# A change to a kernel

A Trainium2 kernel in Tile for eight cores. Each change is traced through the code before it is run; then its result is given, and at the end why.

## The inputs

From the reference program:

~~~python
D_MODEL = 1024
BATCH = 1
SEQ = 2048
DEPTH = 1
CHUNK = 64
NORM_EPS = 1e-6
L2_EPS = 1e-6
CONV_WIDTH = D_MODEL // 2
CONV_K = 3
HGRN_HEADS = 4
HGRN_DK = 128
HGRN_DV = 128
HGRN_WIDTH = HGRN_HEADS * HGRN_DK
GDN_QK_HEADS = 4
GDN_V_HEADS = 8
GDN_DK = 128
GDN_DV = 128
GDN_CONV_K = 4
GDN_QK_WIDTH = GDN_QK_HEADS * GDN_DK
GDN_V_WIDTH = GDN_V_HEADS * GDN_DV
N_BRANCHES = 3
IN_SPLITS = (CONV_WIDTH, CONV_WIDTH, CONV_WIDTH, CONV_WIDTH,
             HGRN_WIDTH, HGRN_WIDTH, HGRN_HEADS * HGRN_DV, HGRN_HEADS * HGRN_DV,
             GDN_QK_WIDTH, GDN_QK_WIDTH, GDN_V_WIDTH, GDN_V_HEADS, GDN_V_HEADS, GDN_V_WIDTH,
             N_BRANCHES * D_MODEL)
IN_COLS = sum(IN_SPLITS)
MIN_F = 1e-30
kernel_name = "hybrid_conv_hgrn2_gdn_gated_merge"
_drawn_inputs = setup_float32
def setup_float32(seed: int = 0) -> dict:
    key = jax.random.key(0)
    ks = jax.random.split(key, 16)
    f32 = jnp.float32
    nrm = lambda k, shape, scale: jax.random.normal(k, shape, f32) * scale
    dt = jnp.exp(jax.random.uniform(ks[7], (DEPTH, GDN_V_HEADS), f32, np.log(1e-3), np.log(1e-1)))
    return {
        "x": nrm(ks[0], (BATCH, SEQ, D_MODEL), 1.0),
        "norm_w": 1.0 + nrm(ks[1], (DEPTH, D_MODEL), 0.02),
        "w_in": nrm(ks[2], (DEPTH, D_MODEL, IN_COLS), D_MODEL ** -0.5),
        "b_gate": nrm(ks[3], (DEPTH, N_BRANCHES * D_MODEL), 0.1),
        "conv_a": nrm(ks[4], (DEPTH, CONV_K, CONV_WIDTH), CONV_K ** -0.5),
        "conv_c": nrm(ks[5], (DEPTH, GDN_CONV_K, 2 * GDN_QK_WIDTH + GDN_V_WIDTH), GDN_CONV_K ** -0.5),
        "a_log": jnp.log(jax.random.uniform(ks[6], (DEPTH, GDN_V_HEADS), f32, 1.0, 16.0)),
        "dt_bias": dt + jnp.log(-jnp.expm1(-dt)),
        "lower_bounds": nrm(ks[8], (DEPTH, HGRN_WIDTH), 0.5),
        "hgrn_norm_w": 1.0 + nrm(ks[9], (DEPTH, HGRN_DV), 0.02),
        "gdn_norm_w": 1.0 + nrm(ks[10], (DEPTH, GDN_DV), 0.02),
        "w_out_a": nrm(ks[11], (DEPTH, CONV_WIDTH, D_MODEL), CONV_WIDTH ** -0.5),
        "w_out_b": nrm(ks[12], (DEPTH, HGRN_HEADS * HGRN_DV, D_MODEL), (HGRN_HEADS * HGRN_DV) ** -0.5),
        "w_out_c": nrm(ks[13], (DEPTH, GDN_V_WIDTH, D_MODEL), GDN_V_WIDTH ** -0.5),
        "w_o": nrm(ks[14], (DEPTH, D_MODEL, D_MODEL), D_MODEL ** -0.5),
        "final_norm_w": 1.0 + nrm(ks[15], (D_MODEL,), 0.02),
    }
def setup_float32(seed=0):
    import zlib
    import numpy as np
    out = dict(_drawn_inputs(seed))
    spreads = {}
    factors = {'norm_w': 3.089,
     'b_gate': 3.016,
     'hgrn_norm_w': 8.0,
     'gdn_norm_w': 8.0,
     'final_norm_w': 2.861}
    for name, (base, spread) in spreads.items():
        noise = np.random.default_rng([zlib.crc32(name.encode()), seed]).standard_normal(out[name].shape)
        drawn = base * np.exp(spread * noise) if base else spread * noise
        out[name] = __import__('jax').numpy.asarray(drawn.astype(out[name].dtype))
    for name, factor in factors.items():
        out[name] = (out[name] * factor).astype(out[name].dtype)
    return out
def setup_inputs():
    return {k: jnp.asarray(v).astype(jnp.bfloat16) for k, v in setup_float32(0).items()}
~~~

## The kernel

This version passes the check below. Parts that the changes do not touch are left out, as marked.

~~~python
import numpy as np
import ml_dtypes
import concourse.bass as bass
import concourse.tile as tile
from concourse import mybir
from concourse.kernels.custom_comms.mesh import tile_mesh_alltoall_device
from concourse.libnrt import PhysicalAddress, get_dma_mask_from_physical, logical_to_physical_core_id
F32 = mybir.dt.float32
BF = mybir.dt.bfloat16
U16 = mybir.dt.uint16
AF = mybir.ActivationFunctionType
OP = mybir.AluOpType
GROUPS = [list(range(8))]
NT = 256
W = NT + 4
KB = 8
EPS = 1e-6
LN_MIN_F = float(np.log(1e-30))
SC = 128.0 ** -0.5
A_B, A_C, A_X, A_Z = 0, 512, 1024, 1536
B_Q, B_F, B_I, B_Z = 2048, 2560, 3072, 3584
C_Q, C_K, C_V, C_BA, C_Z, GATE = 4096, 4608, 5120, 6144, 6160, 7184
V_NORM, V_GATE, V_CA, V_CC, V_HN, V_GN, V_ROWS = 0, 8, 32, 44, 108, 109, 110
def input_shard_spec():
    return {}
def _consts():
    bf = ml_dtypes.bfloat16
    i = np.arange(128)
    eye = np.eye(128, dtype=np.float32)
    lv, hm = [], []
# ... lines 31 to 33 left out
        same = (i[:, None] // (2 * b)) == blk[None, :]
# ... lines 35 to 39 left out
        same = (i[:, None] // (2 * b)) == blk[None, :]
# ... lines 41 to 43 left out
    m1 = (pairs & (i[:, None] > i[None, :])).astype(np.float32)
# ... lines 45 to 56 left out
    selg = np.zeros((128, 8, 128))
# ... lines 58 to 65 left out
    at = 0
# ... lines 67 to 72 left out
    reset = np.ones((128, 1024), np.float32); reset[:, ::128] = 0.0
# ... lines 74 to 77 left out
    reset = reset.astype(bf)
    cf = np.concatenate([eye, np.pad(rows, ((0, 112), (0, 0)))], 1).astype(np.float32)
    flag = np.ones((8, 4, 1), np.float32); flag[0] = 0
    return eye.astype(bf), cb, off, shapes, hmask, reset, cf, flag
def kernel(tc, ins, outs):
# ... lines 83 to 86 left out
    hm_d = nc.inline_tensor(hm_np, name="k_hm")
    rs_d = nc.inline_tensor(reset_np, name="k_rs")
# ... lines 89 to 94 left out
    with ExitStack() as es:
        es.enter_context(nc.allow_low_precision(reason="bf16 operands, fp32 accumulation"))
        keep = es.enter_context(tc.sbuf_pool(name="keep", bufs=1))
        slabs = es.enter_context(tc.sbuf_pool(name="slabs", bufs=4))
        rot = es.enter_context(tc.sbuf_pool(name="rot", bufs=14))
        rot2 = es.enter_context(tc.sbuf_pool(name="rot2", bufs=6))
        tmp = es.enter_context(tc.sbuf_pool(name="tmp", bufs=2))
        mid_es = es.enter_context(ExitStack())
        keepa = mid_es.enter_context(tc.sbuf_pool(name="keepa", bufs=1))
        pp = es.enter_context(tc.psum_pool(name="pp", bufs=3))
        ps = es.enter_context(tc.psum_pool(name="ps", bufs=4))
        pt = es.enter_context(tc.psum_pool(name="pt", bufs=1))
        def K(shape, dt=BF, name=None):
            return keep.tile(shape, dt, name=name)
        def KA(shape, dt=BF, name=None):
            return keepa.tile(shape, dt, name=name)
        def M4(shape, dt=BF):
            return rot.tile(shape, dt, name="m4")
        def M2(shape, dt=BF):
            return rot2.tile(shape, dt, name="m2")
        def ROW(shape, dt=F32):
            return rot2.tile(shape, dt, name="m2")
        act.preload_act_table_set("exp_and_others")
        ident = K([128, 128], BF, "ident")[:]
        act.dma_start(out=ident, in_=id_d[:, :])
        vrow = K([V_ROWS, 128], BF, "vrow")
        for at, nm, n in ((V_NORM, "norm_w", 8), (V_GATE, "b_gate", 24)):
# ... lines 122 to 131 left out
        nc.sync.dma_start(out=xh[:], in_=x_d[0, bass.ds(((pid + 7) % 8) * 256 + 252, 4), :])
        nc.sync.dma_start(out=fl[:], in_=fl_d[bass.ds(pid, 1), :, :].rearrange("a p f -> (a p) f"))
        rb = K([16, 2], BF, "rb")
        dve.memset(rb[:], 0.0)
        nc.gpsimd.dma_start(out=rb[8:16, 0:1], in_=ins["dt_bias"][0, :].rearrange("(p o) -> p o", o=1))
        nc.gpsimd.dma_start(out=rb[8:16, 1:2], in_=ins["a_log"][0, :].rearrange("(p o) -> p o", o=1))
        wba = K([128, KB, 16], BF, "wba")
        nc.gpsimd.dma_start(out=wba[:], in_=w_d[0, :, C_BA:C_BA + 16].rearrange("(k p) c -> p k c", p=128))
        cf = K([128, cf_np.shape[1]], F32, "cf")
        nc.gpsimd.dma_start(out=cf[:], in_=cf_d[:, :])
        def slab(col, n=512):
            t = slabs.tile([128, KB, 512], BF, name="slab")
            nc.sync.dma_start(out=t[:, :, 0:n], in_=w_d[0, :, col:col + n].rearrange("(k p) c -> p k c", p=128))
            return t
        pre = [slab(C_Q), slab(C_Q + 512)]
        cb = K([128, cb_np.shape[1]], BF, "cb")
        nc.sync.dma_start(out=cb[:], in_=cb_d[:, :])
        def cst(k):
            at, n = off[k]
            v = cb[:, at:at + n]
            s = cshape[k]
            if len(s) == 3:
                v = v.rearrange("p (a b) -> p a b", a=s[1])
            if len(s) == 4:
                v = v.rearrange("p (a b c) -> p a b c", a=s[1], b=s[2])
            return v
        lvm, m1, big = cst("lv"), cst("m1"), cst("big")
        eq, oh8, oh12, sel, selg = cst("eq"), cst("oh8"), cst("oh12"), cst("sel"), cst("selg")
        identf = cf[:, 0:128]
        vt_p = pt.tile([128, V_ROWS], BF, name="trp")
        pe.transpose(vt_p[:], vrow[:], ident[0:V_ROWS, 0:V_ROWS])
        vec = K([128, V_ROWS], F32, "vec")
        dve.tensor_copy(vec[:], vt_p[:])
        dve.tensor_scalar(vec[:, V_CA:V_CC], vec[:, V_CA:V_CC], 0.5, None, OP.mult)
        hgb = K([128, 24], F32, "hgb")
        dve.tensor_scalar(hgb[:], vec[:, V_GATE:V_CA], 0.5, None, OP.mult)
        mh = K([128, 1], F32, "mh")
        pool.memset(mh[:], -0.5)
        def rstd(dst, ss, scale):
            pool.tensor_scalar(dst, ss, scale, EPS, OP.mult, OP.add)
            pool.tensor_tensor(dst, dst, mh[0:dst.shape[0], :].broadcast_to(list(dst.shape)), OP.pow)
# ... lines 173 to 177 left out
        junk = tmp.tile([128, 1024], BF, name="R")
        act.activation(junk[:], xt[:, 0, :], AF.Square, accum_out=ss[:, 0:1])
        junk = tmp.tile([128, 1024], BF, name="R")
        dve.scalar_tensor_tensor(junk[:], xt[:, 1, :], 1.0, xt[:, 1, :], OP.mult, OP.mult, accum_out=ss[:, 1:2])
        junk = tmp.tile([128, 1024], BF, name="E")
# ... lines 183 to 189 left out
        for k in range(KB):
            tp = ps.tile([128, W], BF, name="sc")
# ... lines 192 to 194 left out
            if k % 2:
                dve.tensor_scalar(hT[:, k, :], tp[:], vec[:, V_NORM + k:V_NORM + k + 1], None, OP.mult)
            else:
                act.activation(hT[:, k, :], tp[:], AF.Copy, scale=vec[:, V_NORM + k:V_NORM + k + 1])
        def projT(t, j, pst, halo=False, at=0):
            lo, n = (0, W) if halo else (4, NT)
            for k in range(KB):
                pe.matmul(pst[:, at:at + n], t[:, k, j * 128:(j + 1) * 128], hT[:, k, lo:lo + n],
                          start=(k == 0), stop=(k == KB - 1))
        def conv(dst, src, taps, first, vat, nblk, j):
            sc = [vec[:, vat + i * nblk + j:vat + i * nblk + j + 1] for i in range(taps)]
            dve.tensor_scalar(dst, src[:, first:first + NT], sc[0], None, OP.mult)
            for i in range(1, taps):
                dve.scalar_tensor_tensor(dst, src[:, first + i:first + i + NT], sc[i], dst, OP.mult, OP.add)
        rp = ps.tile([16, NT], F32, name="sc")
        for k in range(KB):
            pe.matmul(rp[:], wba[:, k, :], hT[:, k, 4:W], start=(k == 0), stop=(k == KB - 1))
        rbf = K([16, 2], F32, "rbf")
        dve.tensor_copy(rbf[:, 0:1], rb[:, 0:1])
        act.activation(rbf[:, 1:2], rb[:, 1:2], AF.Exp)
        zr = ROW([16, NT])
        act.activation(zr[:], rp[:], AF.Identity, bias=rbf[:, 0:1], scale=cf[0:16, 128:129])
        za = ROW([16, NT])
        act.activation(za[:], zr[:], AF.Abs)
        act.activation(za[:], za[:], AF.Exp, scale=-1.0)
        act.activation(za[:], za[:], AF.Ln, bias=1.0)
        dve.scalar_tensor_tensor(zr[:], zr[:], 0.0, za[:], OP.max, OP.add)
        lr = ROW([16, NT])
        dve.tensor_scalar(lr[:], zr[:], rbf[:, 1:2], -1.0, OP.mult, OP.mult)
# ... lines 224 to 226 left out
        for b in range(2):
            s = slice(b * 128, b * 128 + 128)
            dve.tensor_tensor_scan(gr[:, s], one16[:], lr[:, s], 0.0, OP.mult, OP.add)
        g3 = K([80, NT], BF, "g3")
        dve.memset(g3[:], 0.0)
        dve.tensor_copy(g3[0:16, :], gr[:])
        r1 = ROW([16, NT])
        dve.tensor_tensor(r1[:], gr[:], g3[0:16, :], OP.subtract)
        dve.tensor_copy(g3[32:48, :], r1[:])
        mid = K([16, NT], BF, "mid")
        dve.tensor_copy(mid[:], r1[:])
        dve.tensor_tensor(g3[64:80, :], r1[:], mid[:], OP.subtract)
        np_ = ps.tile([128, 2, 2, 16], F32, name="sc")
        for b in range(2):
            s = slice(b * 128, b * 128 + 128)
            pe.transpose(np_[:, b, 0, :], lr[:, s], identf[0:16, 0:16])
            pe.transpose(np_[:, b, 1, :], gr[:, s], identf[0:16, 0:16])
        nat = K([128, 2, 2, 16], F32, "nat")
        dve.tensor_copy(nat[:], np_[:])
        biasn = K([128, 2, 8], F32, "biasn")
        dve.tensor_tensor(biasn[:], nat[:, :, 0, 0:8], nat[:, :, 1, 8:16], OP.subtract)
        egn = K([128, 2, 8], F32, "egn")
        act.activation(egn[:], nat[:, :, 1, 8:16], AF.Exp)
        hm = K([128, 7, 64], U16, "hm")
        nc.sync.dma_start(out=hm[:], in_=hm_d[:, :].rearrange("p (l c) -> p l c", l=7))
        reset = M2([128, 1024], BF)
        nc.sync.dma_start(out=reset[:], in_=rs_d[:, :])
        fnw = K([128, 1024], BF, "fnw")
        nc.sync.dma_start(out=fnw[:], in_=ins["final_norm_w"][:].partition_broadcast(128))
        qkT = M4([128, 8, NT], BF)
        def qkv(g):
            t = pre[g] if g < 2 else slab(C_Q + g * 512)
            for j in range(4):
                blk = g * 4 + j
                p = pp.tile([128, W], F32, name="p")
                projT(t, j, p, halo=True)
                raw = tmp.tile([128, W], BF, name="craw") if j != 3 else None
                cv = tmp.tile([128, NT], BF, name="cv")
                if j == 3:
                    tap = tmp.tile([128, 4, NT], BF, name="R")
                    for i in range(4):
                        at = V_CC + i * 16 + blk
                        act.activation(tap[:, i, :], p[:, 1 + i:1 + i + NT], AF.Copy, scale=vec[:, at:at + 1])
                    pool.tensor_tensor(tap[:, 0:2, :], tap[:, 0:2, :], tap[:, 2:4, :], OP.add)
                    pool.tensor_tensor(cv[:], tap[:, 0, :], tap[:, 1, :], OP.add)
                else:
                    act.activation(raw[:], p[:], AF.Copy)
                    conv(cv[:], raw, 4, 1, V_CC, 16, blk)
                dst = qkT[:, blk, :] if blk < 8 else vT[:, blk - 8, :]
                th = tmp.tile([128, NT], F32, name="th")
                act.activation(th[:], cv[:], AF.Tanh, scale=0.5)
                dve.scalar_tensor_tensor(dst, th[:], 1.0, cv[:], OP.add, OP.mult)
        for g in range(2):
            qkv(g)
        EGB = M4([128, 8, NT], BF)
        DT = M4([128, 8, 2, 128], BF)
        glB = K([128, 8, 2], F32, "glB")
        for h in range(8):
            gp = ps.tile([128, 2, NT], F32, name="sc")
            pe.matmul(gp[:, 0, :], selg[0:80, h, :], g3[:], start=True, stop=True)
            pe.matmul(gp[:, 1, :], selg[0:80, h, :], g3[:], start=True, stop=False)
            pe.matmul(gp[:, 1, :], ident, big, start=False, stop=True)
            act.activation(EGB[:, h, :], gp[:, 0, :], AF.Exp)
            dve.tensor_copy(glB[:, h, :], gp[:, 0, 127::128])
            for b in range(2):
                act.activation(DT[:, h, b, :], gp[:, 1, b * 128:b * 128 + 128], AF.Exp, bias=biasn[:, b, h:h + 1])
        eglB = K([128, 8, 2], F32, "eglB")
        act.activation(eglB[:], glB[:], AF.Exp)
        ksc = K([128, 2, 8], F32, "ksc")
        dve.tensor_tensor(ksc[:], biasn[:], glB[:].rearrange("p h b -> p b h"), OP.add)
        act.activation(ksc[:], ksc[:], AF.Exp)
        sqk = M4([128, 8, NT], BF)
        dve.tensor_tensor(sqk[:, 4:8, :], qkT[:, 4:8, :], qkT[:, 4:8, :], OP.mult)
        lp = ps.tile([4, NT], F32, name="sc")
        for h in range(4):
            pe.matmul(lp[:], oh8[:, h, 0:4], sqk[:, 4 + h, :], start=(h == 0), stop=(h == 3))
        lrow = ROW([4, NT])
        act.activation(lrow[:], lp[:], AF.Ln, bias=cf[0:4, 130:131])
        lrb = K([4, NT], BF, "lrb")
        act.activation(lrb[:], lrow[:], AF.Exp, scale=-0.5)
        for h in range(4):
            bp = ps.tile([128, NT], F32, name="sc")
            pe.matmul(bp[:], sel[0:4, h, :], lrb[:], start=True, stop=True)
            dve.tensor_tensor(qkT[:, 4 + h, :], qkT[:, 4 + h, :], bp[:], OP.mult)
        def silu2(dst, p):
            th = tmp.tile([128, 2 * NT], F32, name="E")
            act.activation(th[:], p[:], AF.Tanh, scale=0.5)
            dve.scalar_tensor_tensor(dst.rearrange("p a b -> p (a b)"), th[:], 1.0, p[:], OP.add, OP.mult)
        hq = M2([128, 4, NT])
        fz = M4([128, 4, NT], F32)
        t = slab(B_Q)
        for j in range(0, 4, 2):
            p = pp.tile([128, 2 * NT], F32, name="p")
            for jj in range(2):
                projT(t, j + jj, p, at=jj * NT)
            silu2(hq[:, j:j + 2, :], p)
        t = slab(B_F)
        for j in range(0, 4, 2):
            p = pp.tile([128, 2 * NT], F32, name="p")
            for jj in range(2):
                projT(t, j + jj, p, at=jj * NT)
            dve.tensor_scalar(fz[:, j:j + 2, :], p[:].rearrange("p (a b) -> p a b", a=2), LN_MIN_F, None, OP.max)
        hv = KA([128, 2, 512], BF, "hv")
        def hvproj():
            t = slab(B_I)
            for b in range(2):
                p = pp.tile([128, 512], F32, name="p")
                for k in range(KB):
                    pe.matmul(p[:], hT[:, k, 4 + b * 128:132 + b * 128], t[:, k, :], start=(k == 0), stop=(k == KB - 1))
                act.activation(hv[:, b, :], p[:], AF.Copy)
        def bc(ap, n):
            return ap.unsqueeze(1).broadcast_to([ap.shape[0], n] + list(ap.shape[1:]))
        fl2 = lambda a: a.rearrange("p a b -> p (a b)")
        l1 = M4([128, 4, NT], F32)
        act.activation(l1[:], fz[:], AF.Abs)
        act.activation(l1[:], l1[:], AF.Exp, scale=-1.0)
        act.activation(l1[:], l1[:], AF.Ln, bias=1.0)
        dve.scalar_tensor_tensor(fz[:], fz[:], 0.0, l1[:], OP.min, OP.subtract)
        fg = l1
        act.activation(fg[:], fz[:], AF.Exp)
        hk = M2([128, 4, NT])
        dve.tensor_scalar(hk[:], fg[:], -1.0, 1.0, OP.mult, OP.add)
        hg = M4([128, 1024], F32)
        dve.tensor_tensor_scan(hg[:], reset[:], fl2(fz[:]), 0.0, OP.mult, OP.add)
        hk1, hq1 = fl2(hk[:]), fl2(hq[:])
        SCT = KA([128, 8, 128], BF, "SCT")
        for half_ in range(2):
            dp = ps.tile([128, 4, 128], F32, name="sc")
            for i in range(4):
                hb = half_ * 4 + i
                s = slice(hb * 128, hb * 128 + 128)
                pe.matmul(dp[:, i, :], hk1[:, s], hq1[:, s], start=True, stop=True)
            dve.tensor_tensor(SCT[:, half_ * 4:half_ * 4 + 4, :], dp[:], bc(ident, 4), OP.mult)
        def hgrn_level(li):
            b = 1 << li
            n = 1024 // (2 * b)
            R = tmp.tile([128, 1024], BF, name="R")
            if b == 1:
                dve.tensor_tensor(R[:], hq1, fl2(fg[:]), OP.mult)
                L = hk1
            else:
                v = lambda a: a.rearrange("p (n c) -> p n c", c=2 * b)
                df = M4([128, 1024], F32)
                pool.tensor_tensor(v(df[:]), v(hg[:]), v(hg[:])[:, :, b - 1:b].broadcast_to([128, n, 2 * b]), OP.subtract)
                E = tmp.tile([128, 1024], BF, name="E")
                act.activation(v(E[:])[:, :, 0:b], v(df[:])[:, :, 0:b], AF.Exp, scale=-1.0)
                act.activation(v(E[:])[:, :, b:], v(df[:])[:, :, b:], AF.Exp)
                dve.tensor_tensor(v(R[:])[:, :, 0:b], v(E[:])[:, :, 0:b], v(hk1)[:, :, 0:b], OP.mult)
                dve.tensor_tensor(v(R[:])[:, :, b:], v(E[:])[:, :, b:], v(hq1)[:, :, b:], OP.mult)
                L = R[:]
            lp = ps.tile([128, 8, 64], F32, name="sc")
            for hb in range(8):
                s = slice(hb * 128, hb * 128 + 128)
                pe.matmul(lp[:, hb, :], L[:, s], R[:, s].rearrange("p (n two b) -> p n two b", two=2, b=b)[:, :, 1, :],
                          start=True, stop=True)
            msk = tmp.tile([128, 8, 64], BF, name="msk")
            act.activation(msk[:], lp[:], AF.Copy)
            nb = 64 // b
            dve.copy_predicated(SCT[:].rearrange("p h (n two b) -> p h n two b", two=2, b=b)[:, :, :, 1, :],
                                bc(hm[:, li, :].rearrange("p (n b) -> p n b", b=b), 8),
                                msk[:].rearrange("p h (n b) -> p h n b", b=b))
        MT = M4([128, 16, 128], BF)
        MN = M4([128, 16, 128], BF)
        AQ = KA([128, 16, 128], BF, "AQ")
        for qh in range(4):
            kp = ps.tile([128, 2, 2, 128], F32, name="sc")
            for b in range(2):
                s = slice(b * 128, b * 128 + 128)
                pe.matmul(kp[:, b, 0, :], qkT[:, 4 + qh, s], qkT[:, 4 + qh, s], start=True, stop=True)
                pe.matmul(kp[:, b, 1, :], qkT[:, 4 + qh, s], qkT[:, qh, s], start=True, stop=True)
            for e in range(2):
                h = 2 * qh + e
                dve.tensor_tensor(MT[:, 2 * h:2 * h + 2, :], kp[:, :, 0, :], DT[:, h, :, :], OP.mult)
                dve.tensor_tensor(AQ[:, 2 * h:2 * h + 2, :], kp[:, :, 1, :], DT[:, h, :, :], OP.mult)
        T = M4([128, 16, 128], BF)
        U = M4([128, 16, 128], BF)
        for g in range(4):
            gs = slice(g * 4, g * 4 + 4)
            tp = pt.tile([128, 4, 128], BF, name="trp")
            for i in range(4):
                pe.transpose(tp[:, i, :], MT[:, g * 4 + i, :], ident)
            act.activation(MN[:, gs, :], tp[:], AF.Copy)
            mm = tmp.tile([128, 4, 128], BF, name="mm")
            dve.tensor_tensor(mm[:], MN[:, gs, :], bc(m1[:, 0, :], 4), OP.mult)
            dve.tensor_tensor(T[:, gs, :], bc(ident, 4), mm[:], OP.subtract)
            mm = tmp.tile([128, 4, 128], BF, name="mm")
            pool.tensor_tensor(mm[:], MT[:, gs, :], bc(m1[:, 1, :], 4), OP.mult)
            pool.tensor_tensor(U[:, gs, :], bc(ident, 4), mm[:], OP.subtract)
        def solve_level(li):
            b = 2 << li
            last = b == 64
            def half(ap, which):
                return ap.rearrange("p (n two b) -> p n two b", two=2, b=b)[:, :, which, :]
            def half4(ap, which):
                return ap.rearrange("p g (n two b) -> p (g n) two b", two=2, b=b)[:, :, which, :]
            for g in range(4):
                gs = slice(g * 4, g * 4 + 4)
                xp = ps.tile([128, 4, 2, 64], F32, name="sc")
                for i in range(4):
                    hb = g * 4 + i
                    if not last:
                        pe.matmul(xp[:, i, 0, :], MT[:, hb, :], half(T[:, hb, :], 0), start=True, stop=True)
                    pe.matmul(xp[:, i, 1, :], MN[:, hb, :], half(U[:, hb, :], 1), start=True, stop=True)
                xs = tmp.tile([128, 4, 2, 64], BF, name="xs")
                w0 = 1 if last else 0
                dve.tensor_tensor(xs[:, :, w0:2, :], xp[:, :, w0:2, :], bc(lvm[:, li].rearrange("p (w c) -> p w c", w=2)[:, w0:2, :] if False else lvm[:, li, w0:2, :], 4), OP.mult)
                yp = ps.tile([128, 2, 4, 64], F32, name="sc")
                for wi, X in ((0, T), (1, U)):
                    if last and wi == 0:
                        continue
                    v = half4(X[:, gs, :], wi)
                    pe.matmul(yp[:, wi].rearrange("p g (n b) -> p (g n) b", b=b), ident, v, start=True, stop=False)
                    for i in range(4):
                        hb = g * 4 + i
                        pe.matmul(yp[:, wi, i, :], (T if wi else U)[:, hb, :], xs[:, i, wi, :], start=False, stop=(i == 3))
                for wi, X in ((0, T), (1, U)):
                    if last and wi == 0:
                        continue
                    act.activation(half4(X[:, gs, :], wi), yp[:, wi].rearrange("p g (n b) -> p (g n) b", b=b), AF.Copy)
        vT = M4([128, 8, NT], BF)
        hgrn_level(0)
        for li in range(6):
            solve_level(li)
            if li < 2:
                qkv(2 + li)
            if li == 2:
                hvproj()
            hgrn_level(li + 1)
        pool.tensor_tensor(sqk[:, 0:4, :], qkT[:, 0:4, :], qkT[:, 0:4, :], OP.mult)
        lq = ps.tile([4, NT], F32, name="sc")
        for h in range(4):
            pe.matmul(lq[:], oh8[:, h, 0:4], sqk[:, h, :], start=(h == 0), stop=(h == 3))
        qss = K([4, NT], BF, "qss")
        dve.tensor_scalar(qss[:], lq[:], 4 * EPS, 4 * EPS / SC ** 2, OP.add, OP.mult)
        KS = M4([128, 16, 128], BF)
        RV = [M4([128, 8, 256]) for _ in range(2)]
        for qh in range(4):
            tp = pt.tile([128, 2, 128], BF, name="trp")
# ... lines 465 to 471 left out
        for h in range(0, 8, 2):
            tp = pt.tile([128, 4, 128], BF, name="trp")
# ... lines 474 to 476 left out
        QI = EGB
# ... lines 478 to 480 left out
        UU = KA([128, 16, 128], BF, "UU")
        WW = M4([128, 16, 128])
# ... lines 483 to 485 left out
        QB = KA([128, 8, 3, 128], BF, "QB")
        send = KA([128, 8, 324], BF, "send")
        for h in range(8):
            up = ps.tile([128, 2, 256], F32, name="sc")
# ... lines 490 to 493 left out
        for h in range(8):
            qp = ps.tile([128, 4, 128], F32, name="sc")
# ... lines 496 to 502 left out
        for g in range(2):
            bp = ps.tile([128, 4, 128], F32, name="sc")
# ... lines 505 to 508 left out
        for h in range(8):
            fp = ps.tile([128, 3, 128], F32, name="sc")
# ... lines 511 to 516 left out
        E = tmp.tile([128, 1024], BF, name="E")
# ... lines 518 to 523 left out
        E = tmp.tile([128, 1024], BF, name="E")
        act.activation(E[:], df[:], AF.Exp)
        ksT = tmp.tile([128, 1024], BF, name="R")
# ... lines 527 to 530 left out
        for half_ in range(2):
            tp = pt.tile([128, 4, 128], BF, name="trp")
# ... lines 533 to 539 left out
        for h in range(4):
            sp = ps.tile([128, 2, 128], F32, name="sc")
# ... lines 542 to 559 left out
        S = KA([128, 8, 192], BF, "S")
# ... lines 561 to 563 left out
        for r in range(7):
# ... lines 565 to 567 left out
            sp = ps.tile([128, 128], F32, name="sc")
# ... lines 569 to 571 left out
        SI = KA([128, 8, 192], BF, "SI")
# ... lines 573 to 575 left out
        yaT = K([128, 4, NT], BF, "yaT")
        tcx, tx, tb, tz = slab(A_C), slab(A_X), slab(A_B), slab(A_Z)
        for j in range(4):
            p1 = pp.tile([128, W], F32, name="p")
            projT(tx, j, p1, halo=True)
            ax = tmp.tile([128, W], BF, name="craw")
            act.activation(ax[:], p1[:], AF.Copy)
            p2 = pp.tile([128, W], F32, name="p")
            projT(tcx, j, p2, halo=True)
            cx = tmp.tile([128, W], BF, name="cx")
            dve.tensor_tensor(cx[:], p2[:], ax[:], OP.mult)
            cv = tmp.tile([128, NT], BF, name="cv")
            conv(cv[:], cx, 3, 2, V_CA, 4, j)
            p3 = pp.tile([128, 2 * NT], F32, name="p")
            projT(tb, j, p3, at=0)
            projT(tz, j, p3, at=NT)
            th = tmp.tile([128, NT], F32, name="th")
            act.activation(th[:], p3[:, NT:], AF.Tanh, scale=0.5)
            sz = tmp.tile([128, NT], BF, name="sz")
            dve.scalar_tensor_tensor(sz[:], th[:], 1.0, p3[:, NT:], OP.add, OP.mult)
            dve.tensor_tensor(cv[:], cv[:], p3[:, 0:NT], OP.mult)
            dve.tensor_tensor(yaT[:, j, :], cv[:], sz[:], OP.mult)
        zs = K([128, 12, NT], BF, "zs")
        for g, col in enumerate((B_Z, C_Z, C_Z + 512)):
            t = slab(col)
            for j in range(0, 4, 2):
                p = pp.tile([128, 2 * NT], F32, name="p")
                for jj in range(2):
                    projT(t, j + jj, p, at=jj * NT)
                silu2(zs[:, g * 4 + j:g * 4 + j + 2, :], p)
        gt = K([128, 24, NT], BF, "gt")
        for g in range(6):
            t = slab(GATE + g * 512)
            for j in range(0, 4, 2):
                p = pp.tile([128, 2 * NT], F32, name="p")
                for jj in range(2):
                    projT(t, j + jj, p, at=jj * NT)
                for jj in range(2):
                    c = g * 4 + j + jj
                    last_tanh = act.activation(gt[:, c, :], p[:, jj * NT:jj * NT + NT], AF.Tanh, scale=0.5, bias=hgb[:, c:c + 1])
        with tc.issue_after(last_tanh.ins):
            ln_set = act.preload_act_table_set("natural_log_exp_and_others")
        wa = slabs.tile([128, 4, 1024], BF, name="slab")
        nc.sync.dma_start(out=wa[:], in_=ins["w_out_a"][0].rearrange("(k p) c -> p k c", p=128))
        wb = slabs.tile([128, 4, 1024], BF, name="slab")
        nc.sync.dma_start(out=wb[:], in_=ins["w_out_b"][0].rearrange("(k p) c -> p k c", p=128))
        def slab2(nm):
            r = []
            for i in range(2):
                t = slabs.tile([128, KB, 512], BF, name="slab")
                nc.sync.dma_start(out=t[:], in_=ins[nm][0, :, i * 512:i * 512 + 512].rearrange("(k p) c -> p k c", p=128))
                r.append(t)
            return r
        wc = slab2("w_out_c")
        ytb = M4([128, 4, NT])
        ytc = M4([128, 8, NT])
        yv = lambda h: ytb[:, h, :] if h < 4 else ytc[:, h - 4, :]
        rowp = pt.tile([12, NT], F32, name="trp")
        pe.matmul(rowp[:], eq[0:4, :], qss[:], start=True, stop=False)
        for h in range(12):
            op = ps.tile([128, NT], F32, name="sc")
# ... lines 637 to 642 left out
            else:
                g = h - 4
                pe.matmul(op[:], SI[:, g, 0:128], QB[:, g, 0:2, :].rearrange("p a b -> p (a b)"), start=True, stop=False)
                for b in range(2):
                    pe.matmul(op[:, b * 128:b * 128 + 128], UU[:, 2 * g + b, :], AQ[:, 2 * g + b, :], start=False, stop=False)
                pe.matmul(op[:, 128:256], B1[:, g, :], QB[:, g, 2, :], start=False, stop=True)
                nw = vec[:, V_GN:V_GN + 1]
            sq = tmp.tile([128, NT], BF, name="sq")
            act.activation(sq[:], op[:], AF.Square)
            pe.matmul(rowp[:], oh12[:, h, :], sq[:], start=False, stop=(h == 11))
            dve.scalar_tensor_tensor(yv(h), op[:], nw, zs[:, h, :], OP.mult, OP.mult)
        rrb = K([12, NT], BF, "rrb")
        rrow = ROW([12, NT])
        with tc.issue_after(ln_set.ins):
            act.activation(rrow[:], rowp[:], AF.Ln, bias=cf[0:12, 129:130])
        act.activation(rrb[:], rrow[:], AF.Exp, scale=-0.5)
        for h in range(12):
            bp = ps.tile([128, NT], F32, name="sc")
            pe.matmul(bp[:], sel[0:12, h, :], rrb[:], start=True, stop=True)
            dve.tensor_tensor(yv(h), yv(h), bp[:], OP.mult)
        mid_es.close()
        tail = es.enter_context(tc.sbuf_pool(name="tail", bufs=1))
        every = [[None] + [tail.tile([128, 1024], BF, name="every%d_%d" % (b, r)) for r in range(1, 8)] for b in range(2)]
        xt2 = M4([128, 2, 1024])
        for b in range(2):
            nc.sync.dma_start(out=xt2[:, b, :], in_=x_d[0, bass.ds(pid * 256 + b * 128, 128), :])
        wo = []
        for i in range(4):
            t = M4([128, 4, 512])
            nc.sync.dma_start(out=t[:], in_=ins["w_o"][0, (i % 2) * 512:(i % 2) * 512 + 512, (i // 2) * 512:(i // 2) * 512 + 512]
                              .rearrange("(k p) c -> p k c", p=128))
            wo.append(t)
        sso = K([128, 2, 3], F32, "sso")
        near = lambda a, b: get_dma_mask_from_physical(a, b) == 0xFFFF
        with tc.collective(replica_groups=GROUPS, shared_outs=[t[:] for e in every for t in e[1:]], sems=4) as cc:
            for b in range(2):
                bs = slice(b * 128, b * 128 + 128)
                mT = M2([128, 8, 128])
                for d in range(8):
                    ds_ = slice(d * 128, d * 128 + 128)
                    pa = pp.tile([128, 3, 128], F32, name="p")
                    for k in range(4):
                        pe.matmul(pa[:, 0, :], wa[:, k, ds_], yaT[:, k, bs], start=(k == 0), stop=(k == 3))
                    for k in range(4):
                        pe.matmul(pa[:, 1, :], wb[:, k, ds_], ytb[:, k, bs], start=(k == 0), stop=(k == 3))
                    for k in range(8):
                        pe.matmul(pa[:, 2, :], wc[d // 4][:, k, (d % 4) * 128:(d % 4) * 128 + 128], ytc[:, k, bs],
                                  start=(k == 0), stop=(k == 7))
                    m3 = tmp.tile([128, 3, 128], BF, name="m3")
                    dve.scalar_tensor_tensor(m3[:], gt[:, d::8, bs], 1.0, pa[:], OP.add, OP.mult)
                    dve.tensor_tensor(m3[:, 0, :], m3[:, 0, :], m3[:, 1, :], OP.add)
                    dve.tensor_tensor(mT[:, d, :], m3[:, 0, :], m3[:, 2, :], OP.add)
                res = M4([128, 1024], F32)
                fin = M2([128, 1024])
                for n in range(2):
                    ns = slice(n * 512, n * 512 + 512)
                    p = pp.tile([128, 512], F32, name="p")
                    for k in range(8):
                        pe.matmul(p[:], mT[:, k, :], wo[2 * n + k // 4][:, k % 4, :], start=(k == 0), stop=(k == 7))
                    dve.scalar_tensor_tensor(res[:, ns], p[:], 0.5, xt2[:, b, ns], OP.mult, OP.add)
                    junk = tmp.tile([128, 512], BF, name="msk")
                    act.activation(junk[:], res[:, ns], AF.Square, accum_out=sso[:, b, n:n + 1])
                    if n == 0:
                        pool.tensor_scalar(sso[:, b, 2:3], sso[:, b, 0:1], 1.0 / 1024, EPS, OP.mult, OP.add)
                rr = tmp.tile([128, 1], F32, name="rr")
                act.activation(rr[:], sso[:, b, 1:2], AF.Ln, scale=1.0 / 1024, bias=sso[:, b, 2:3])
                act.activation(rr[:], rr[:], AF.Exp, scale=-0.5)
                fh = tmp.tile([128, 512], BF, name="msk")
                act.activation(fh[:], res[:, 512:1024], AF.Copy, scale=rr[:])
                dve.scalar_tensor_tensor(fin[:, 0:512], res[:, 0:512], rr[:], fnw[:, 0:512], OP.mult, OP.mult)
                dve.tensor_tensor(fin[:, 512:1024], fh[:], fnw[:, 512:1024], OP.mult)
                for arm in tc.SwitchCoreId([mybir.EngineType.Pool], n=256):
                    rank = arm.logical % 8
# ... lines 716 to 737 left out
~~~

## The check

Each version is built for the chip and then run in the instruction-level simulator with its race detector on. The run must end, and the outputs must be finite and agree with the reference within bounds. A version can fail by a data race, a semaphore race, a deadlock, NaN or inf, wrong values, a read of memory that it has not written, or a refusal by the build. The simulator fills memory that was never written with NaN and refuses most reads of bytes that still belong to an earlier tile. Tile gives a tile its slot at its first write; tiles of one tag take their slots in the order in which the code first writes them, while other ready work may be reordered; a deadlock over slots is found when the kernel is built.

## Change 1, to the kernel above

~~~diff
--- before.py
+++ after.py
@@ -143,9 +143,14 @@
             t = slabs.tile([128, KB, 512], BF, name="slab")
             nc.sync.dma_start(out=t[:, :, 0:n], in_=w_d[0, :, col:col + n].rearrange("(k p) c -> p k c", p=128))
             return t
-        pre = [slab(C_Q), slab(C_Q + 512)]
+        pre = [slab(B_F), slab(C_Q)]
+        reset = M2([128, 1024], BF)
+        nc.sync.dma_start(out=reset[:], in_=rs_d[:, :])
+        pre.append(slab(C_K))
         cb = K([128, cb_np.shape[1]], BF, "cb")
         nc.sync.dma_start(out=cb[:], in_=cb_d[:, :])
+        hm = K([128, 7, 64], U16, "hm")
+        nc.sync.dma_start(out=hm[:], in_=hm_d[:, :].rearrange("p (l c) -> p l c", l=7))
         def cst(k):
             at, n = off[k]
             v = cb[:, at:at + n]
@@ -206,6 +211,23 @@
             dve.tensor_scalar(dst, src[:, first:first + NT], sc[0], None, OP.mult)
             for i in range(1, taps):
                 dve.scalar_tensor_tensor(dst, src[:, first + i:first + i + NT], sc[i], dst, OP.mult, OP.add)
+        def bc(ap, n):
+            return ap.unsqueeze(1).broadcast_to([ap.shape[0], n] + list(ap.shape[1:]))
+        def silu2(dst, p):
+            th = tmp.tile([128, 2 * NT], F32, name="E")
+            act.activation(th[:], p[:], AF.Tanh, scale=0.5)
+            dve.scalar_tensor_tensor(dst.rearrange("p a b -> p (a b)"), th[:], 1.0, p[:], OP.add, OP.mult)
+        gt = K([128, 24, NT], BF, "gt")
+        def gate(g):
+            t = slab(GATE + g * 512)
+            for j in range(0, 4, 2):
+                p = pp.tile([128, 2 * NT], F32, name="p")
+                for jj in range(2):
+                    projT(t, j + jj, p, at=jj * NT)
+                for jj in range(2):
+                    c = g * 4 + j + jj
+                    ta = act.activation(gt[:, c, :], p[:, jj * NT:jj * NT + NT], AF.Tanh, scale=0.5, bias=hgb[:, c:c + 1])
+            return ta
         rp = ps.tile([16, NT], F32, name="sc")
         for k in range(KB):
             pe.matmul(rp[:], wba[:, k, :], hT[:, k, 4:W], start=(k == 0), stop=(k == KB - 1))
@@ -217,7 +239,20 @@
         za = ROW([16, NT])
         act.activation(za[:], zr[:], AF.Abs)
         act.activation(za[:], za[:], AF.Exp, scale=-1.0)
-        act.activation(za[:], za[:], AF.Ln, bias=1.0)
+        fz = M4([128, 4, NT], F32)
+        t = pre[0]
+        for j in range(0, 4, 2):
+            p = pp.tile([128, 2 * NT], F32, name="p")
+            for jj in range(2):
+                projT(t, j + jj, p, at=jj * NT)
+            dve.tensor_scalar(fz[:, j:j + 2, :], p[:].rearrange("p (a b) -> p a b", a=2), LN_MIN_F, None, OP.max)
+        l1 = M4([128, 4, NT], F32)
+        act.activation(l1[:], fz[:], AF.Abs)
+        e1 = act.activation(l1[:], l1[:], AF.Exp, scale=-1.0)
+        with tc.issue_after(e1.ins):
+            e1 = act.activation(za[:], za[:], AF.Ln, bias=1.0)
+        with tc.issue_after(e1.ins):
+            act.activation(l1[:], l1[:], AF.Ln, bias=1.0)
         dve.scalar_tensor_tensor(zr[:], zr[:], 0.0, za[:], OP.max, OP.add)
         lr = ROW([16, NT])
         dve.tensor_scalar(lr[:], zr[:], rbf[:, 1:2], -1.0, OP.mult, OP.mult)
@@ -247,15 +282,17 @@
         dve.tensor_tensor(biasn[:], nat[:, :, 0, 0:8], nat[:, :, 1, 8:16], OP.subtract)
         egn = K([128, 2, 8], F32, "egn")
         act.activation(egn[:], nat[:, :, 1, 8:16], AF.Exp)
-        hm = K([128, 7, 64], U16, "hm")
-        nc.sync.dma_start(out=hm[:], in_=hm_d[:, :].rearrange("p (l c) -> p l c", l=7))
-        reset = M2([128, 1024], BF)
-        nc.sync.dma_start(out=reset[:], in_=rs_d[:, :])
-        fnw = K([128, 1024], BF, "fnw")
-        nc.sync.dma_start(out=fnw[:], in_=ins["final_norm_w"][:].partition_broadcast(128))
+        fl2 = lambda a: a.rearrange("p a b -> p (a b)")
+        dve.scalar_tensor_tensor(fz[:], fz[:], 0.0, l1[:], OP.min, OP.subtract)
+        fg = l1
+        act.activation(fg[:], fz[:], AF.Exp)
+        hk = M2([128, 4, NT])
+        dve.tensor_scalar(hk[:], fg[:], -1.0, 1.0, OP.mult, OP.add)
+        hg = M4([128, 1024], F32)
+        dve.tensor_tensor_scan(hg[:], reset[:], fl2(fz[:]), 0.0, OP.mult, OP.add)
         qkT = M4([128, 8, NT], BF)
         def qkv(g):
-            t = pre[g] if g < 2 else slab(C_Q + g * 512)
+            t = pre[1 + g] if g < 2 else slab(C_Q + g * 512)
             for j in range(4):
                 blk = g * 4 + j
                 p = pp.tile([128, W], F32, name="p")
@@ -278,16 +315,20 @@
                 dve.scalar_tensor_tensor(dst, th[:], 1.0, cv[:], OP.add, OP.mult)
         for g in range(2):
             qkv(g)
+        gate(0)
         EGB = M4([128, 8, NT], BF)
         DT = M4([128, 8, 2, 128], BF)
         glB = K([128, 8, 2], F32, "glB")
+        glp = ps.tile([128, 8, 2], F32, name="sc")
+        for h in range(8):
+            pe.matmul(glp[:, h, :], selg[0:80, h, :], g3[:, 127::128], start=True, stop=True)
+        dve.tensor_copy(glB[:], glp[:])
         for h in range(8):
             gp = ps.tile([128, 2, NT], F32, name="sc")
             pe.matmul(gp[:, 0, :], selg[0:80, h, :], g3[:], start=True, stop=True)
             pe.matmul(gp[:, 1, :], selg[0:80, h, :], g3[:], start=True, stop=False)
             pe.matmul(gp[:, 1, :], ident, big, start=False, stop=True)
             act.activation(EGB[:, h, :], gp[:, 0, :], AF.Exp)
-            dve.tensor_copy(glB[:, h, :], gp[:, 0, 127::128])
             for b in range(2):
                 act.activation(DT[:, h, b, :], gp[:, 1, b * 128:b * 128 + 128], AF.Exp, bias=biasn[:, b, h:h + 1])
         eglB = K([128, 8, 2], F32, "eglB")
@@ -308,24 +349,13 @@
             bp = ps.tile([128, NT], F32, name="sc")
             pe.matmul(bp[:], sel[0:4, h, :], lrb[:], start=True, stop=True)
             dve.tensor_tensor(qkT[:, 4 + h, :], qkT[:, 4 + h, :], bp[:], OP.mult)
-        def silu2(dst, p):
-            th = tmp.tile([128, 2 * NT], F32, name="E")
-            act.activation(th[:], p[:], AF.Tanh, scale=0.5)
-            dve.scalar_tensor_tensor(dst.rearrange("p a b -> p (a b)"), th[:], 1.0, p[:], OP.add, OP.mult)
         hq = M2([128, 4, NT])
-        fz = M4([128, 4, NT], F32)
         t = slab(B_Q)
         for j in range(0, 4, 2):
             p = pp.tile([128, 2 * NT], F32, name="p")
             for jj in range(2):
                 projT(t, j + jj, p, at=jj * NT)
             silu2(hq[:, j:j + 2, :], p)
-        t = slab(B_F)
-        for j in range(0, 4, 2):
-            p = pp.tile([128, 2 * NT], F32, name="p")
-            for jj in range(2):
-                projT(t, j + jj, p, at=jj * NT)
-            dve.tensor_scalar(fz[:, j:j + 2, :], p[:].rearrange("p (a b) -> p a b", a=2), LN_MIN_F, None, OP.max)
         hv = KA([128, 2, 512], BF, "hv")
         def hvproj():
             t = slab(B_I)
@@ -334,20 +364,7 @@
                 for k in range(KB):
                     pe.matmul(p[:], hT[:, k, 4 + b * 128:132 + b * 128], t[:, k, :], start=(k == 0), stop=(k == KB - 1))
                 act.activation(hv[:, b, :], p[:], AF.Copy)
-        def bc(ap, n):
-            return ap.unsqueeze(1).broadcast_to([ap.shape[0], n] + list(ap.shape[1:]))
-        fl2 = lambda a: a.rearrange("p a b -> p (a b)")
-        l1 = M4([128, 4, NT], F32)
-        act.activation(l1[:], fz[:], AF.Abs)
-        act.activation(l1[:], l1[:], AF.Exp, scale=-1.0)
-        act.activation(l1[:], l1[:], AF.Ln, bias=1.0)
-        dve.scalar_tensor_tensor(fz[:], fz[:], 0.0, l1[:], OP.min, OP.subtract)
-        fg = l1
-        act.activation(fg[:], fz[:], AF.Exp)
-        hk = M2([128, 4, NT])
-        dve.tensor_scalar(hk[:], fg[:], -1.0, 1.0, OP.mult, OP.add)
-        hg = M4([128, 1024], F32)
-        dve.tensor_tensor_scan(hg[:], reset[:], fl2(fz[:]), 0.0, OP.mult, OP.add)
+        gate(1)
         hk1, hq1 = fl2(hk[:]), fl2(hq[:])
         SCT = KA([128, 8, 128], BF, "SCT")
         for half_ in range(2):
@@ -394,10 +411,9 @@
                 s = slice(b * 128, b * 128 + 128)
                 pe.matmul(kp[:, b, 0, :], qkT[:, 4 + qh, s], qkT[:, 4 + qh, s], start=True, stop=True)
                 pe.matmul(kp[:, b, 1, :], qkT[:, 4 + qh, s], qkT[:, qh, s], start=True, stop=True)
-            for e in range(2):
-                h = 2 * qh + e
-                dve.tensor_tensor(MT[:, 2 * h:2 * h + 2, :], kp[:, :, 0, :], DT[:, h, :, :], OP.mult)
-                dve.tensor_tensor(AQ[:, 2 * h:2 * h + 2, :], kp[:, :, 1, :], DT[:, h, :, :], OP.mult)
+            for i, X in ((0, MT), (1, AQ)):
+                dve.tensor_tensor(X[:, 4 * qh:4 * qh + 4, :].rearrange("p (e b) t -> p e b t", e=2),
+                                  bc(kp[:, :, i, :], 2), DT[:, 2 * qh:2 * qh + 2, :, :], OP.mult)
         T = M4([128, 16, 128], BF)
         U = M4([128, 16, 128], BF)
         for g in range(4):
@@ -410,8 +426,8 @@
             dve.tensor_tensor(mm[:], MN[:, gs, :], bc(m1[:, 0, :], 4), OP.mult)
             dve.tensor_tensor(T[:, gs, :], bc(ident, 4), mm[:], OP.subtract)
             mm = tmp.tile([128, 4, 128], BF, name="mm")
-            pool.tensor_tensor(mm[:], MT[:, gs, :], bc(m1[:, 1, :], 4), OP.mult)
-            pool.tensor_tensor(U[:, gs, :], bc(ident, 4), mm[:], OP.subtract)
+            dve.tensor_tensor(mm[:], MT[:, gs, :], bc(m1[:, 1, :], 4), OP.mult)
+            dve.tensor_tensor(U[:, gs, :], bc(ident, 4), mm[:], OP.subtract)
         def solve_level(li):
             b = 2 << li
             last = b == 64
@@ -449,6 +465,7 @@
             solve_level(li)
             if li < 2:
                 qkv(2 + li)
+                gate(2 + li)
             if li == 2:
                 hvproj()
             hgrn_level(li + 1)
@@ -603,18 +620,7 @@
                 for jj in range(2):
                     projT(t, j + jj, p, at=jj * NT)
                 silu2(zs[:, g * 4 + j:g * 4 + j + 2, :], p)
-        gt = K([128, 24, NT], BF, "gt")
-        for g in range(6):
-            t = slab(GATE + g * 512)
-            for j in range(0, 4, 2):
-                p = pp.tile([128, 2 * NT], F32, name="p")
-                for jj in range(2):
-                    projT(t, j + jj, p, at=jj * NT)
-                for jj in range(2):
-                    c = g * 4 + j + jj
-                    last_tanh = act.activation(gt[:, c, :], p[:, jj * NT:jj * NT + NT], AF.Tanh, scale=0.5, bias=hgb[:, c:c + 1])
-        with tc.issue_after(last_tanh.ins):
-            ln_set = act.preload_act_table_set("natural_log_exp_and_others")
+        gate(4)
         wa = slabs.tile([128, 4, 1024], BF, name="slab")
         nc.sync.dma_start(out=wa[:], in_=ins["w_out_a"][0].rearrange("(k p) c -> p k c", p=128))
         wb = slabs.tile([128, 4, 1024], BF, name="slab")
@@ -653,9 +659,11 @@
             dve.scalar_tensor_tensor(yv(h), op[:], nw, zs[:, h, :], OP.mult, OP.mult)
         rrb = K([12, NT], BF, "rrb")
         rrow = ROW([12, NT])
-        with tc.issue_after(ln_set.ins):
-            act.activation(rrow[:], rowp[:], AF.Ln, bias=cf[0:12, 129:130])
+        act.activation(rrow[:], rowp[:], AF.Ln, bias=cf[0:12, 129:130])
         act.activation(rrb[:], rrow[:], AF.Exp, scale=-0.5)
+        last_tanh = gate(5)
+        with tc.issue_after(last_tanh.ins):
+            act.preload_act_table_set("natural_log_exp_and_others")
         for h in range(12):
             bp = ps.tile([128, NT], F32, name="sc")
             pe.matmul(bp[:], sel[0:12, h, :], rrb[:], start=True, stop=True)
@@ -663,6 +671,8 @@
         mid_es.close()
         tail = es.enter_context(tc.sbuf_pool(name="tail", bufs=1))
         every = [[None] + [tail.tile([128, 1024], BF, name="every%d_%d" % (b, r)) for r in range(1, 8)] for b in range(2)]
+        fnw = K([128, 1024], BF, "fnw")
+        nc.sync.dma_start(out=fnw[:], in_=ins["final_norm_w"][:].partition_broadcast(128))
         xt2 = M4([128, 2, 1024])
         for b in range(2):
             nc.sync.dma_start(out=xt2[:, b, :], in_=x_d[0, bass.ds(pid * 256 + b * 128, 128), :])
@@ -675,30 +685,32 @@
         sso = K([128, 2, 3], F32, "sso")
         near = lambda a, b: get_dma_mask_from_physical(a, b) == 0xFFFF
         with tc.collective(replica_groups=GROUPS, shared_outs=[t[:] for e in every for t in e[1:]], sems=4) as cc:
+            mT = M4([128, 8, NT])
+            for d in range(8):
+                ds_ = slice(d * 128, d * 128 + 128)
+                pa = pp.tile([128, 2, NT], F32, name="p")
+                for k in range(4):
+                    pe.matmul(pa[:, 0, :], wa[:, k, ds_], yaT[:, k, :], start=(k == 0), stop=(k == 3))
+                for k in range(4):
+                    pe.matmul(pa[:, 1, :], wb[:, k, ds_], ytb[:, k, :], start=(k == 0), stop=(k == 3))
+                pc = pp.tile([128, NT], F32, name="p")
+                for k in range(8):
+                    pe.matmul(pc[:], wc[d // 4][:, k, (d % 4) * 128:(d % 4) * 128 + 128], ytc[:, k, :], start=(k == 0), stop=(k == 7))
+                m3 = tmp.tile([128, 2, NT], BF, name="m3")
+                dve.scalar_tensor_tensor(m3[:], gt[:, d:d + 9:8, :], 1.0, pa[:], OP.add, OP.mult)
+                mc = tmp.tile([128, NT], BF, name="mc")
+                dve.scalar_tensor_tensor(mc[:], gt[:, 16 + d, :], 1.0, pc[:], OP.add, OP.mult)
+                dve.tensor_tensor(m3[:, 0, :], m3[:, 0, :], m3[:, 1, :], OP.add)
+                dve.tensor_tensor(mT[:, d, :], m3[:, 0, :], mc[:], OP.add)
             for b in range(2):
                 bs = slice(b * 128, b * 128 + 128)
-                mT = M2([128, 8, 128])
-                for d in range(8):
-                    ds_ = slice(d * 128, d * 128 + 128)
-                    pa = pp.tile([128, 3, 128], F32, name="p")
-                    for k in range(4):
-                        pe.matmul(pa[:, 0, :], wa[:, k, ds_], yaT[:, k, bs], start=(k == 0), stop=(k == 3))
-                    for k in range(4):
-                        pe.matmul(pa[:, 1, :], wb[:, k, ds_], ytb[:, k, bs], start=(k == 0), stop=(k == 3))
-                    for k in range(8):
-                        pe.matmul(pa[:, 2, :], wc[d // 4][:, k, (d % 4) * 128:(d % 4) * 128 + 128], ytc[:, k, bs],
-                                  start=(k == 0), stop=(k == 7))
-                    m3 = tmp.tile([128, 3, 128], BF, name="m3")
-                    dve.scalar_tensor_tensor(m3[:], gt[:, d::8, bs], 1.0, pa[:], OP.add, OP.mult)
-                    dve.tensor_tensor(m3[:, 0, :], m3[:, 0, :], m3[:, 1, :], OP.add)
-                    dve.tensor_tensor(mT[:, d, :], m3[:, 0, :], m3[:, 2, :], OP.add)
                 res = M4([128, 1024], F32)
                 fin = M2([128, 1024])
                 for n in range(2):
                     ns = slice(n * 512, n * 512 + 512)
                     p = pp.tile([128, 512], F32, name="p")
                     for k in range(8):
-                        pe.matmul(p[:], mT[:, k, :], wo[2 * n + k // 4][:, k % 4, :], start=(k == 0), stop=(k == 7))
+                        pe.matmul(p[:], mT[:, k, bs], wo[2 * n + k // 4][:, k % 4, :], start=(k == 0), stop=(k == 7))
                     dve.scalar_tensor_tensor(res[:, ns], p[:], 0.5, xt2[:, b, ns], OP.mult, OP.add)
                     junk = tmp.tile([128, 512], BF, name="msk")
                     act.activation(junk[:], res[:, ns], AF.Square, accum_out=sso[:, b, n:n + 1])
~~~

### Trace

1. Hunks in order.
 - `pre` becomes `[slab(B_F), slab(C_Q)]` plus `slab(C_K)`. `reset` (tag m2) and `hm` load earlier.
 - `bc`, `silu2`, `gt` and a new `gate(g)` are defined early; `gate` takes one `slab` tile and two `p` tiles.
 - The B_F projection, `l1` and the Ln calls move up, with two `issue_after` blocks.
 - The `fz`, `fg`, `hk` and `hg` computation moves before `qkT`; `fnw` leaves this place.
 - `qkv` uses `pre[1 + g]`.
 - `gate(0)` is added, and `glB` is now filled from a new `glp` (tag sc).
 - The old `silu2`, B_F and `bc`/`l1` blocks are removed, and `gate(1)` is added.
 - MT and AQ are written by one instruction per `X` per `qh`.
 - The U product moves from pool to dve.
 - `gate(2 + li)` is added in the level loop.
 - The six-trip gate loop is replaced by `gate(4)`, and `gate(5)` comes after `rrb`, followed by the table preload.
 - `fnw` loads near the tail.
 - The merge runs once at width NT: `mT` is tagged m4, `pa` and `pc` are tagged p, and `mc` is a new tmp tag.

2. `pre` indices. `pre[0]` is B_F, read by `t = pre[0]` for `fz`. `qkv(0)` takes `pre[1]` = C_Q, and `qkv(1)` takes `pre[2]` = C_K = 4608 = C_Q + 512. The columns agree with the old code. Three of the four slab slots are held at that point.

3. Does tag m2 (6 slots) stall? The first-write order of the m2 tiles allocated in the printed lines is reset, zr, za, lr, r1, hk, lrow, hq, rrow, fin; left-out lines, 224 to 226 among them, may add tiles. `reset` stays live until `dve.tensor_tensor_scan(hg[:], reset[:], ...)`, which needs `fz`, and `fz` needs `l1`. `l1`'s Ln follows za's Ln, and za is written third. The scan needs neither `hk` nor `r1`, so `reset` is released without any m2 tile later than za. zr and za end with the `lr` and `zr` instructions. No cycle is seen.

4. The ACT chain. `e1` is first the Exp of `l1`, then the Ln of `za`, and the second block queues `l1`'s Ln behind that. The dependencies run forward: abs, exp, za Ln, l1 Ln. `za` is written by Abs and Exp before its Ln. The chain is acyclic.

5. `glp`. The tile is [128, 8, 2] fp32, 64 bytes per partition, inside one bank. Each `pe.matmul(glp[:, h, :], ..., g3[:, 127::128], start=True, stop=True)` is a closed group on its own two columns. The Trainium skill's PSUM page says `first_mm` clears bits and not data, so head 0's columns survive head 7's start. Columns 127 and 255 of g3 are the same ones that `gp[:, 0, 127::128]` used. The values agree.

6. MT/AQ. `bc(kp[:, :, i, :], 2)` has shape [128, 2(e), 2(b), 128]; element (e, b) reads kp[:, b, i]. `DT[:, 2*qh:2*qh+2]` has the same shape. The output index 4*qh + 2e + b equals 2*h + b with h = 2*qh + e. For qh = 0 it covers 0 to 3, for qh = 3 it covers 12 to 15. Only one input is in PSUM, as the PSUM page demands of VectorE. This closes.

7. Merge arithmetic. `gt[:, d:d + 9:8, :]` gives d and d+8; for d = 7, 7:16:8 gives 7 and 15. `gt[:, 16 + d]` is the third branch. `pa` is 2 × 256 × 4 = 2048 bytes, one bank. `mT[:, k, bs]` slices the right half for each b. `mT` is 8 × 256 × 2 = 4096 bytes, the size of other m4 tiles. With ytb, ytc, xt2, four wo and two res, ten m4 tiles are needed of 14. The tmp growth is small: m3 by 256 bytes per buffer and mc at 512 per buffer, 1536 bytes in all.

8. Slab traffic in the first part. The order is B_F, C_Q, C_K, gate0, B_Q, gate1, qkv2, gate2, qkv3, gate3, B_I. Each tile is read only by projections that follow its own load and come before any later slab user in the tag p order. B_Q needs B_F's slot, which is free after `fz`. No stall arises there.

9. Slab traffic at the end. After `gate(4)` come `wa`, `wb`, then `slab2("w_out_c")` with two tiles. `slabs` has `bufs=4` and all of these are `name="slab"`. When the four are written, they fill slots 1 to 4. The next slab in code order is `last_tanh = gate(5)`, whose `t = slab(GATE + g * 512)` is the fifth. Which of the four can be released before it?

10. The printed readers of the four. `wa[:, k, ds_]` and `wb[:, k, ds_]` are read in the merge for d = 0 to 7, so they end at d = 7. `wc[0]` is read for d = 0 to 3 and `wc[1]` for d = 4 to 7. No printed line before the merge reads any of them. The earliest release is therefore `wc[0]`, after the `pc` matmuls of d = 3.

11. Can the scheduler run d = 0 to 3 of the merge ahead of `gate(5)`? On data alone it could: d = 0 to 3 read gt blocks 0 to 3, 8 to 11 and 16 to 19, which gates 0 to 4 write, while `gate(5)` writes 20 to 23. The merge also needs `yv`, which does not depend on `gate(5)`. So the data flow has no cycle, and the PSUM tag decides.

12. The tag p. `gate(5)` writes `p = pp.tile([128, 2 * NT], F32, name="p")` twice, first by `projT(t, j + jj, p, ...)`, which reads its slab `t`. The merge writes `pa = pp.tile([128, 2, NT], F32, name="p")` and `pc` under the same name. Tiles of one tag are first written in code order, so `pa` for d = 0 may not be written before both `gate(5)` tiles are. Three buffers do not help, because the order and not the count holds `pa` back.

13. The cycle, closed with slots:
 - `gate(5)`'s first p tile waits for the slab DMA.
 - The DMA waits for a slab slot, held by wa, wb, wc0 and wc1.
 - The nearest release, wc0, waits for `pc` at d = 3.
 - `pc` and `pa` wait in tag p behind `gate(5)`'s first p tile.

 In the old code all six gate slabs came before `wa`, so every slab slot was freed by projections earlier in tag p. Moving `gate(5)` past the four weight loads removes that.

14. Could the DMA of `wa` fall after `gate(5)`'s slab? Tag order forbids it: `wa`, `wb` and both `wc` tiles are written earlier in the code. Could `mid_es.close()` free a slab? It closes only `keepa`; `slabs` was entered on `es`.

15. Other places, briefly. `fnw` is written by its DMA before both reads in the b loop. `hm` and `reset` are written before use. The preload after `last_tanh` only queues behind gate 5's tanh. Lines 31 to 77 of `_consts` and the tail lines 716 to 737 are left out or partly left out, but none of them owns a slab or a p tile in what is printed.

16. Weighing. Values, shapes and PSUM use in the rewritten merge and gates come out consistent. The one fault that holds on every schedule is the slot cycle between `gate(5)`'s slab and the merge through tag p. It is met when slots are assigned at build time, before any simulation, so the forecast is a deadlock found by the build.

Verdict before the run: it deadlocks (chance of passing: 4 in 100).

### Result

The version deadlocked.

~~~text
concourse.bass_interp.DeadlockException: Deadlock detected!
Tile slab_2586 (needed by I-2587, InstDMACopy from kernel.py::144) is waiting for a slot of tag 'slab' (without tag= or offset=, a tile's tag is its name) of pool 'slabs' (bufs=4); all of that tag's slots are held by slab_2462, slab_2464, slab_2466, slab_2468.
If the tiles on a line above must be live at the same time, raise bufs= for their tag or give some of them another tag.
Core 0, ins I-2589, InstMatmult from kernel.py::207 deadlocked waiting for instruction I-2587, InstDMACopy from kernel.py::144 to complete in instruction I-2589
Core 0, ins I-2590, InstMatmult from kernel.py::207 deadlocked waiting for instruction I-2587, InstDMACopy from kernel.py::144 to complete in instruction I-2590
Core 0, ins I-2590, InstMatmult from kernel.py::207 deadlocked waiting for instruction I-2589, InstMatmult from kernel.py::207 to start in instruction I-2590
Core 0, ins I-2591, InstMatmult from kernel.py::207 deadlocked waiting for instruction I-2590, InstMatmult from kernel.py::207 to start in instruction I-2591
Core 0, ins I-2594, InstMatmult from kernel.py::207 deadlocked waiting for instruction I-2587, InstDMACopy from /
~~~

## Trying a fix

Step 13 found this: `slab_2586` is the slab of `gate(5)`; `slab_2462`, `slab_2464`, `slab_2466` and `slab_2468` are `wa`, `wb` and the two `wc` tiles. The repair can keep a slot for `gate(5)`; loading `wc` after it does that and leaves `gate(5)` in place.

~~~diff
--- before.py
+++ after.py
@@ -633,5 +633,4 @@
                 r.append(t)
             return r
-        wc = slab2("w_out_c")
         ytb = M4([128, 4, NT])
         ytc = M4([128, 8, NT])
@@ -663,4 +662,5 @@
         act.activation(rrb[:], rrow[:], AF.Exp, scale=-0.5)
         last_tanh = gate(5)
+        wc = slab2("w_out_c")
         with tc.issue_after(last_tanh.ins):
             act.preload_act_table_set("natural_log_exp_and_others")
~~~

With `wa` and `wb` held, `gate(5)` takes a third slot and `wc[0]` the fourth. `wc[1]` takes the slot that the projections of `gate(5)` free, and those need only `hT` and tag p buffers ahead of the merge. Slab count and space do not change. The printed readers of `wc` are all in the merge. What remains is a fault that the deadlock hid, in the left-out lines or the space total; that is a modest risk. Chance of passing: 88 in 100.

The patched version passed the check.

The run confirms that the order of slab loads was the fault; the patched version was not run on a chip. The patch cures it, but `wc[1]` may no longer load before the matmuls of `gate(5)`. Moving only the second `wc` load would also leave a slot. "those need only `hT` and tag p buffers" is false: `projT` also reads `t`, the slab. No run tested the other hunks alone.

## Why change 1 failed

The rule that decides the case is given with the check: tiles of one tag are first written in code order. It binds both tags here. In `slab` it places the loads of `wa`, `wb` and `wc` ahead of the one in `gate(5)`, and in tag `p` it places the merge behind `gate(5)`.

In the passing kernel all six gate slabs came before `wa`, so their projections freed the slots.

On a chip. The build stops while the instructions are being ordered, so no program exists and nothing reaches a chip.

The trace in hindsight. Steps 9 to 13 decided it: step 9 counts four held slots and a fifth request, step 10 finds the earliest release at d = 3, and step 12 shows that order in tag `p` holds the merge back. Step 11 rightly tested the escape that data flow alone would have left open.

Step 3 rested partly on left-out lines 224 to 226. The patched version keeps the other hunks of change 1, so its pass settles the doubts of steps 3 to 7 as far as the check goes.

To carry over. When a block that loads a tile is moved past loads of long-lived tiles of the same tag, count the slots held at its new place, and check whether the first release waits for the moved block, either for its data or through the order of another tag, such as a PSUM tag, in which the moved block writes first.
